# A change to a kernel

A Trainium2 kernel in Tile. Each change is traced through the code before it is run; then its result is given, and at the end why.

## The inputs

From the reference program:

~~~python
D_MODEL = 1024
BATCH = 1
SEQ = 512
DEPTH = 1
BRANCH_WIDTH = D_MODEL
N_BRANCH = 3
EPS = 1e-6
NEG_INF = -1e30
FORCED = 1e4
LRU_WIDTH = BRANCH_WIDTH
LRU_BLOCKS = 8
LRU_BLOCK = LRU_WIDTH // LRU_BLOCKS
CONV_WIDTH = 4
LRU_C = 8.0
NSA_HEADS = 16
NSA_KV_HEADS = 4
NSA_GROUP = NSA_HEADS // NSA_KV_HEADS
NSA_HEAD_DIM = BRANCH_WIDTH // NSA_HEADS
NSA_WIDTH = NSA_HEADS * NSA_HEAD_DIM
CMP_BLOCK = 32
CMP_STRIDE = 16
CMP_HIDDEN = 256
SLC_BLOCK = 64
SLC_TOP_N = 8
SLC_Q_BLOCK = 64
WINDOW = 256
Q_BLOCK = 128
GLA_HEADS = 4
GLA_KEY_WIDTH = D_MODEL // 2
GLA_VALUE_WIDTH = BRANCH_WIDTH
GLA_DK = GLA_KEY_WIDTH // GLA_HEADS
GLA_DV = GLA_VALUE_WIDTH // GLA_HEADS
GLA_GATE_RANK = 16
GLA_TAU = 16.0
GLA_CHUNK = 32
REL_BUCKETS = 32
REL_MAX_EXACT = 16
REL_MAX_DIST = 128
D_FF = -(-8 * D_MODEL // (3 * 256)) * 256
IN_WIDTH = sum(IN_SIZES)
DEPTH_2 = 2
N_MIXERS = 2
SSD_D_INNER = 2 * D_MODEL
SSD_HEAD_DIM = 64
SSD_N_HEADS = SSD_D_INNER // SSD_HEAD_DIM
SSD_N_GROUPS = 4
def setup_inputs(seed=0):
    out = dict(first_inputs(seed))
    for name, value in second_inputs(seed + 1).items():
        if name != "x":
            out[name + "_2"] = value
    return out
def setup_inputs(seed=0):
    import zlib
    import numpy as np
    out = dict(_drawn_inputs(seed))
    spreads = {}
    factors = {'lru_b_gates': 8.0,
     'ssd_conv_b_2': 8.0,
     'ssd_d_2': 8.0,
     'ssd_norm_w_2': 8.0,
     'moe_b_router_group_2': 8.0,
     'moe_b_router_expert_2': 7.078}
    for name, (base, spread) in spreads.items():
        noise = np.random.default_rng([zlib.crc32(name.encode()), seed]).standard_normal(out[name].shape)
        drawn = base * np.exp(spread * noise) if base else spread * noise
        out[name] = jnp.asarray(drawn.astype(out[name].dtype))
    for name, factor in factors.items():
        out[name] = (out[name] * factor).astype(out[name].dtype)
    return out
~~~

## The kernel

This version passes the check below. Parts that the changes do not touch are left out, as marked.

~~~python
import math
from contextlib import ExitStack
import numpy as np
import concourse.bass as bass
import concourse.tile as tile
from concourse import mybir
F = mybir.dt.float32
R = mybir.dt.float32r
BF = mybir.dt.bfloat16
I32 = mybir.dt.int32
U32 = mybir.dt.uint32
AF = mybir.ActivationFunctionType
OP = mybir.AluOpType
# ... lines 14 to 44 left out
    def tile(self, shape, dtype, **kw):
        n = int(np.prod(shape[1:]))
        v = self.t[:shape[0], self.at:self.at + n]
        self.at += n
        return v if len(shape) == 2 else v.rearrange("p (a b) -> p a b", b=shape[-1])
# ... lines 50 to 112 left out
class Base:
# ... lines 114 to 160 left out
    def split(self, raw, hi, lo):
        nc = self.nc
        nc.scalar.activation(hi, raw, AF.Copy)
        nc.vector.tensor_tensor(lo, raw, hi, op=OP.subtract)
# ... lines 165 to 171 left out
    def piece(self, segs, r0, kn):
# ... lines 173 to 175 left out
        for j, half in enumerate(self.wslot().half):
# ... lines 177 to 187 left out
            (self.second if j else nc.vector).tensor_tensor(lo[:, :, :o], t[:, :, :o], h, op=OP.subtract)
# ... lines 189 to 257 left out
    def split2(self, halves):
# ... lines 259 to 261 left out
        for j, (t, lo) in enumerate(halves):
            h = hi[:, 4 * j:4 * j + 4, :t.shape[2]]
            if self.late > 0:
                nc.scalar.activation(h, t, AF.Identity, bias=self.zero)
            else:
                nc.scalar.activation(h, t, AF.Copy)
            (nc.gpsimd if j or self.late > 0 else nc.vector).tensor_tensor(lo, t, h, op=OP.subtract)
# ... lines 269 to 310 left out
    def rsqrt(self, pool, ss, scale, eps, name, r=None):
        n = ss.shape[1]
        v = pool.tile([128, n], F, name=name + "v")
        self.nc.vector.tensor_scalar(v, ss, scale, eps, op0=OP.mult, op1=OP.add)
# ... lines 315 to 317 left out
    def softplus(self, pool, out, y, n, name):
# ... lines 319 to 322 left out
        nc.scalar.activation(z, ab, AF.Exp, scale=-1.0)
# ... lines 324 to 345 left out
    def transpose_split(self, src, hi, lo, t, res=False):
        nc = self.nc
        c = slice(128 * t, 128 * t + 128)
        for h in range(2):
# ... lines 350 to 358 left out
            nc.vector.tensor_tensor(L, v, H, op=OP.subtract)
class Block1:
# ... lines 361 to 405 left out
    def lru(self, hT, yd, side):
# ... lines 407 to 412 left out
        def conv(n, j, T, ps):
# ... lines 414 to 419 left out
            nc.scalar.activation(xc, ps, AF.Identity, bias=self.v_cb[:, n:n + 1], scale=cw(3))
            for w in (2, 1, 0):
                nc.vector.scalar_tensor_tensor(xc, xp[:, w:w + 512], cw(w), xc, op0=OP.mult, op1=OP.add)
            def gates():
                th = []
                for g in range(2):
# ... lines 426 to 428 left out
                    nc.scalar.activation(h, pg, AF.Tanh, bias=self.hbg[:, g * 8 + n:g * 8 + n + 1], scale=0.5)
                    th.append(h)
                t = t4[:, j]
                nc.scalar.activation(t, th[0], AF.Tanh, bias=self.m2sp[:, n:n + 1], scale=self.m2sp[:, n:n + 1])
                e = q.tile([128, 512], F, name="e")
                nc.scalar.activation(e, th[0], AF.Exp, bias=self.m4sp[:, n:n + 1], scale=self.m4sp[:, n:n + 1])
                r0 = q.tile([128, 512], F, name="r0", tag="r0")
                nc.vector.tensor_scalar(r0, e, 0.5, 0.5, op0=OP.mult, op1=OP.add)
                nc.vector.scalar_tensor_tensor(e, t, 1.0, r0, op0=OP.subtract, op1=OP.mult)
# ... lines 438 to 443 left out
        def gate(j, T, ps):
            v = T[3][:, j]
            nc.scalar.activation(v, ps, AF.Copy)
            def gelu():
# ... lines 448 to 450 left out
                nc.scalar.activation(s, s, AF.Tanh, scale=0.044715 * math.sqrt(2.0 / math.pi))
                nc.vector.scalar_tensor_tensor(v, s, 1.0, v, op0=OP.add, op1=OP.mult)
            later.append(gelu)
        def tail(n, T):
            t4, a4, u4, g4 = T
            nc.scalar.activation(t4, t4, AF.Sqrt, scale=-0.25)
# ... lines 457 to 491 left out
    def nsa_tables(self, st, q):
# ... lines 493 to 499 left out
        self.cb = p.tile([128, 16, 56], F, name="cb")
# ... lines 501 to 507 left out
        nc.vector.tensor_tensor(tb, tb, t31, op=OP.subtract)
# ... lines 509 to 512 left out
        nc.gpsimd.memset(self.cb[:, :, 0:15], 0.0)
        nc.gpsimd.memset(self.cb[:, :, 31:56], BIG)
        nc.vector.tensor_tensor(self.cb[:, :, 15:31], ps[:, :256].rearrange("p (c h) -> p h c", h=16),
                                self.cc("cmask")[:, None, :].to_broadcast([128, 16, 16]), op=OP.add)
    def nsa_skew(self):
# ... lines 518 to 522 left out
        nc.vector.tensor_copy(tb.rearrange("p (u h) -> p u h", h=16), self.ntb[:, None, :].to_broadcast([32, 8, 16]))
# ... lines 524 to 528 left out
        for u in range(8):
            nc.sync.dma_start(self.skew[:, 16 * u:16 * u + 16], rv[16 * u:16 * u + 16][:, None, :].to_broadcast([16, 16, 384]))
# ... lines 531 to 561 left out
    def cmp_hidden(self, ty):
# ... lines 563 to 567 left out
        for m in range(2):
# ... lines 569 to 576 left out
            s = q.tile([128, 124], F, name="cs")
# ... lines 578 to 580 left out
            nc.scalar.activation(s, s, AF.Tanh, scale=math.sqrt(2.0 / math.pi))
# ... lines 582 to 587 left out
    def cmp_out(self, ty):
# ... lines 589 to 591 left out
        if ty == 0:
# ... lines 593 to 599 left out
            for e in range(2):
                r = slice(64 * e, 64 * e + 64)
                nc.scalar.activation(self.kcH[r], z, AF.Copy)
                nc.vector.tensor_tensor(self.kcL[r, e::2], z[:, e::2], self.kcH[0:64, e::2], op=OP.subtract)
        else:
# ... lines 605 to 614 left out
            nc.vector.tensor_tensor(zl, z, zh, op=OP.subtract)
# ... lines 616 to 619 left out
    def nsa_q(self, g, x):
# ... lines 621 to 623 left out
        def ev(j, ps):
            for h in range(2):
                s = ps[64 * h:64 * h + 64]
                hi = Q[H, 2 * j + h]
                nc.scalar.activation(hi, s, AF.Copy, scale=0.125)
                nc.vector.scalar_tensor_tensor(Q[L, 2 * j + h], s, 0.125, hi, op0=OP.mult, op1=OP.subtract)
        yield from self.g_fm2([(self.a["w_in"][0], 2048 + 256 * g, 256)], x, ev)
    def nsa_kv(self, hf, x):
# ... lines 632 to 638 left out
        def ev_k(j, ps):
            for g in range(2):
# ... lines 641 to 644 left out
                nc.vector.tensor_tensor(KL[r, j], s, KH[r, j], op=OP.subtract)
                nc.scalar.activation(KH[64 - 64 * g:128 - 64 * g, j], s, AF.Copy)
        def ev_v(t, ps):
            v = ps[:, 0:256].rearrange("p (y g d) -> p y g d", y=2, g=2)
            for g in range(2):
                V = self.nV[2 * hf + g]
                nc.scalar.activation(V[:, t, :, 0:64], v[:, :, g], AF.Copy)
                nc.vector.tensor_tensor(V[:, t, :, 64:128], v[:, :, g], V[:, t, :, 0:64], op=OP.subtract)
        yield from self.g_fm2([(w_in, 3584 + o, 128), (w_in, 4096 + o, 128)], x, ev_k)
        yield from self.g_tm2([(w_in, 3840 + o, 128), (w_in, 4352 + o, 128)], x, ev_v)
    def nsa_gates(self, x):
        nc, w_in = self.nc, self.a["w_in"][0]
        def ev(j, ps):
            gt = self.cq.tile([48, 512], F, name="gt")
            nc.scalar.activation(gt, ps[0:48], AF.Tanh, scale=0.5)
# ... lines 660 to 671 left out
    def nsa_cmp(self, g):
        nc, sp = self.nc, self.nsp
        Q = self.nQ[g]
        pc = self.mm("pc", "lg")
        pcv = pc.rearrange("p (b h c) -> p b h c", b=4, h=4)
# ... lines 677 to 683 left out
        for b in range(4):
            nc.vector.tensor_tensor(C[:, b], pcv[:, b], self.cb[:, 4 * g:4 * g + 4, 24 - 8 * b:56 - 8 * b], op=OP.add)
# ... lines 686 to 688 left out
        nc.vector.tensor_tensor(Cf, Cf, m[:, :, None].to_broadcast([128, 16, 32]), op=OP.subtract)
        nc.scalar.activation(Cf, Cf, AF.Exp)
# ... lines 691 to 695 left out
        nc.vector.tensor_tensor(lv, lv, self.cc("cvalid")[:, :, None].to_broadcast([128, 4, 4]), op=OP.mult)
        nc.gpsimd.tensor_tensor(Cf, Cf, l[:, :, None].to_broadcast([128, 16, 32]), op=OP.mult)
        return C
    def nsa_a(self, g, b, ty, out):
# ... lines 700 to 712 left out
        for h in range(4):
# ... lines 714 to 723 left out
            nc.vector.tensor_tensor_reduce(out=s, in0=ps[:, at:at + n], in1=self.ring[h][:, o:o + n], scale=1.0,
                                           scalar=-3.0e38, op0=OP.add, op1=OP.max, accum_out=M[:, h:h + 1])
            S.append(s)
            if h % 2:
                m = slice(h - 1, h + 1)
                nc.vector.tensor_scalar(M[:, m], M[:, m], -1.0, None, op0=OP.mult)
                for i in (h - 1, h):
                    nc.scalar.activation(S[i], S[i], AF.Exp, bias=M[:, i:i + 1], accum_out=L[:, i:i + 1])
# ... lines 732 to 785 left out
    def nsa(self, x, yd, fills):
# ... lines 787 to 790 left out
        bias = self.in_slot("nsa_bias", 5, [128, 4, 256], F, 10240)
# ... lines 792 to 795 left out
        for n, (g, b, ty) in enumerate(steps):
# ... lines 797 to 802 left out
            if n < 31:
                if n % 8 == 1 and g < 3:
                    self.nsa_bias(g + 1, lambda h: bias[:, h])
                if n % 8 == 7:
                    fill.flush()
                    for h in range(4):
                        (nc.scalar.copy if h % 2 else nc.gpsimd.tensor_copy)(self.ring[h][:, 256:512], bias[:, h])
# ... lines 810 to 837 left out
    def gla_project(self, h, x, p):
# ... lines 839 to 843 left out
        def ev_qk(j, ps):
            nc.scalar.activation(qk[:, j], ps, AF.Copy, scale=(128.0 ** -0.5, 1.0)[j])
        def ev_v(t, ps):
            nc.scalar.activation(v[:, t], ps[:, :256], AF.Copy)
        def ev_og(t, ps):
            o = og[:, t]
            nc.scalar.activation(o, ps[:, :256], AF.Tanh, scale=0.5)
# ... lines 851 to 854 left out
    def gla_head(self, h, yd):
# ... lines 856 to 862 left out
        nc.scalar.activation(la, pg, AF.Abs, bias=self.v_ba[:, h:h + 1])
        nc.scalar.activation(la, la, AF.Exp, scale=-1.0)
        nc.scalar.activation(la, la, AF.Ln, bias=1.0)
        m = q.tile([128, 512], F, name="lm")
        nc.vector.tensor_scalar(m, pg, self.v_ba[:, h:h + 1], 0.0, op0=OP.add, op1=OP.min)
        nc.vector.tensor_tensor(la, m, la, op=OP.subtract)
# ... lines 869 to 883 left out
        nc.vector.tensor_tensor(kE.rearrange("p (n i) -> p n i", i=32), ge[:, :, None].to_broadcast([128, 16, 32]),
                                Gc, op=OP.subtract)
        nc.scalar.activation(kE, kE, AF.Exp, scale=1.0 / 16.0)
        nc.vector.tensor_tensor(kE, kE, qk[:, 1], op=OP.mult)
        yield
        nc.gpsimd.tensor_tensor(kD.rearrange("p (n i) -> p n i", i=128),
                                ge[:, 3:16:4][:, :, None].to_broadcast([128, 4, 128]),
                                G.rearrange("p (n i) -> p n i", i=128), op=OP.subtract)
        at = self.mm("at", "lg")
        for c in range(4):
            E = self.E[c % 2]
            for m_ in range(4):
                i = 4 * c + m_
                nc.scalar.activation(E[:, m_, 32 * m_:], G[:, 128 * c + 32 * m_:128 * c + 128], AF.Exp,
                                     scale=1.0 / 16.0, bias=gn[:, i:i + 1])
            qv = q.tile([128, 4, 128], F, name="qv")
            nc.vector.tensor_tensor(qv, E, qk[:, 0, 128 * c:128 * c + 128][:, None, :].to_broadcast([128, 4, 128]),
# ... lines 901 to 906 left out
            if c == 0:
                nc.scalar.activation(kD, kD, AF.Exp, scale=1.0 / 16.0)
                nc.gpsimd.tensor_tensor(kD, kD, qk[:, 1], op=OP.mult)
                nc.scalar.activation(qG, G, AF.Exp, scale=1.0 / 16.0)
                nc.gpsimd.tensor_tensor(qG, qG, qk[:, 0], op=OP.mult)
                eg = q.tile([128, 4], F, name="eg")
                nc.scalar.activation(eg, ge[:, 3:16:4], AF.Exp, scale=1.0 / 16.0)
        aT = q.tile([128, 4, 128], F, name="aT")
        nc.vector.tensor_tensor(aT, at.rearrange("p (c q) -> p c q", c=4),
                                self.cc("le")[:, None, :].to_broadcast([128, 4, 128]), op=OP.mult)
# ... lines 917 to 967 left out
    def merge_gates(self, hT, b, p, th, lin, cols, keep=None):
        nc = self.nc
        for c in range(1024 // cols):
            def ev(j, ps):
                t = p.tile([128, 512], F, name="mth", bufs=2 if keep else 8)
                nc.scalar.activation(t, ps, AF.Tanh, scale=0.5)
# ... lines 974 to 979 left out
    def merge_branch(self, b, yd, acc, p, th, mh):
# ... lines 981 to 987 left out
        for c in range(2):
            def ev(j, ps):
# ... lines 990 to 996 left out
                if b == 2:
                    hi, lo = mh[0][:, 4 * c + j], mh[1][:, 4 * c + j]
                    nc.scalar.activation(hi, o, AF.Copy, scale=0.5)
                    nc.vector.scalar_tensor_tensor(lo, o, 0.5, hi, op0=OP.mult, op1=OP.subtract)
# ... lines 1001 to 1035 left out
    def ffn(self, hT, x1):
# ... lines 1037 to 1039 left out
        with ExitStack() as s2:
# ... lines 1041 to 1044 left out
            for part, (c0, c1) in enumerate(((0, 6), (6, 11))):
                H = {}
                for c in range(c0, c1):
                    sg = [None] * 2
                    def ev(j, ps):
                        if j < 2:
                            sg[j] = p.tile([128, 512], F, name="sg", bufs=4)
                            nc.scalar.activation(sg[j], ps, AF.Tanh, scale=0.5)
                            nc.vector.scalar_tensor_tensor(sg[j], sg[j], 1.0, ps, op0=OP.add, op1=OP.mult)
                        else:
# ... lines 1055 to 1058 left out
                            nc.scalar.activation(hi, t, AF.Copy, scale=0.5)
                            nc.vector.scalar_tensor_tensor(lo, t, 0.5, hi, op0=OP.mult, op1=OP.subtract)
# ... lines 1061 to 1131 left out
                        self.ntp = self.pool(s3, "nsat", bufs=2)
                        self.nsp = self.pool(s3, "nsas", side="right")
                        proj = self.gla_project(0, x, gh)
                        self.nsa(x, yd[1], [
                            ([self.nsa_q(2, x)], 4),
                            ([self.nsa_kv(1, x)], 8),
                            ([self.nsa_q(3, x), part(proj, 4)], 8),
                            ([proj], 8)])
                    self.order = range(5)
                    sr.close()
                    gh = [gh, self.pool(s2, "glah1", bufs=1)]
                    self.gp2 = self.pool(s2, "gla2", bufs=1)
                    self.gp3 = self.pool(s2, "gla3", bufs=2)
                    self.gla_setup(self.gp2)
                    tp = self.pool(sr, "mth", side="right")
                    rest = self.gla(x, yd[2], lambda h: self.gla_project(h, x, gh[h % 2]),
                                    self.merge_gates(hT, 1, tp, th, self.g_fm2, 256))
                    rest.flush()
                sb.close()
                self.banks(s1, mm=4)
                with ExitStack() as s2:
                    mp = self.pool(s2, "mrg1")
                    mh = [mp.tile([128, 8, 512], R, name=f"mh{i}") for i in range(2)]
                    with ExitStack() as s3:
                        p = self.pool(s3, "mrg2", bufs=1)
                        acc = p.tile([128, 8, 512], F, name="macc")
                        for b in (1, 0, 2):
                            if b == 0:
                                th = [tp.tile([128, 512], F, name="mth", bufs=8) for _ in range(8)]
                                for j, t in enumerate(th):
                                    nc.sync.dma_start(t, td[j])
                            elif b == 2:
                                th = []
                                for _ in self.merge_gates(hT, b, tp, th, self.g_fm, 512):
                                    pass
                            self.merge_branch(b, yd[b], acc, p, th, mh)
                    sr.close()
                    self.xres = self.pool(st, "xres", side="right")
                    x1 = self.xres.tile([128, 4, D], F, name="x1")
                    self.x = x1
                    self.moe_setup()
                    self.block1_out(mh, x1, hT)
                self.ffn(hT, x1)
class Block2:
    ALPHA = 4.0 ** 0.25
    def ln_stats(self, p, x, t, sums, j, out=(None, None)):
        nc = self.nc
        nm = p.tile([128, 1], F, name="lnm", bufs=4) if out[0] is None else out[0]
        nc.vector.tensor_tensor(nm, sums[:, 0:1], sums[:, 1:2], op=OP.add)
        nc.vector.tensor_scalar(nm, nm, -1.0 / D, None, op0=OP.mult)
        ss = p.tile([128, 1], F, name="lnss", bufs=4)
        nc.scalar.activation(j, x[:, t], AF.Square, bias=nm, accum_out=ss)
        return nm, self.rsqrt(p, ss, 1.0 / D, 1e-5, "ln", out[1])
    def ln_apply(self, x, t, stats, g, b, y):
        nc = self.nc
        nm, r = stats
        nc.vector.scalar_tensor_tensor(y, x[:, t], nm, g, op0=OP.add, op1=OP.mult)
        nc.vector.scalar_tensor_tensor(x[:, t], y, r, b, op0=OP.mult, op1=OP.add)
    def bc_row(self, t, ap):
        self.nc.sync.dma_start(t, bass.AP(tensor=ap.tensor, offset=ap.offset, ap=[[0, 128], [1, t.shape[1]]]))
    def ssd(self, x):
        nc, a, tc = self.nc, self.a, self.tc
        w = a["ssd_w_in_2"][0]
        with ExitStack() as st:
            self.banks(st, mm=4)
            xT = self.stage_in("xTs")
            q = self.pool(st, "ssd2", bufs=2)
            p = self.pool(st, "ssd3")
            s1 = st.enter_context(ExitStack())
            q1 = self.pool(s1, "ssd1", bufs=2)
            for t in range(4):
                self.transpose_split(x[:, t], xT[0], xT[1], t)
            hw = self.load_cols(p, [a["ssd_conv_w_2"][0].rearrange("w (k p) -> (w k) p", p=128),
                                    a["ssd_conv_b_2"].rearrange("a (k p) -> (a k) p", p=128)],
                                q1.tile([128, 128], F, name="cbm"), "vec2")
            nc.vector.tensor_scalar(hw, hw, 0.5, None, op0=OP.mult)
            dtb = self.row(p, a["ssd_dt_bias_2"][0], 32, "dtb")
            ar = self.row(p, a["ssd_a_log_2"][0], 32, "alog")
            dr = self.row(p, a["ssd_d_2"][0], 32, "dskip")
            nc.scalar.activation(ar, ar, AF.Exp)
            xx = lambda k: (xT[0][:, k], xT[1][:, k])
            dt_ = p.tile([128, 4, 32], F, name="dt")
            dte = p.tile([128, 4, 32], F, name="dte")
            cs = p.tile([128, 4, 32], F, name="cs")
            ecs = p.tile([128, 4, 32], F, name="ecs")
            cd = p.tile([128, 4, 32], F, name="cd")
            csd = tc.dram_tile([32, 512], F, name="csd")
            def ev_dt(j, ps):
                z = Scratch(q.tile([128, 2048], F, name="dtz", tag="xsT"))
                r = z.tile([32, 512], F)
                nc.scalar.activation(r, ps[:32], AF.Copy)
                pt = self.tp()
                for c in range(4):
                    nc.tensor.transpose(pt[:, 32 * c:32 * c + 32], r[:, 128 * c:128 * c + 128], self.ident[:32, :32])
                y = z.tile([128, 4, 32], F)
                nc.vector.tensor_tensor(y, pt[:, :128].rearrange("p (c e) -> p c e", c=4),
                                        dtb[:, None, :].to_broadcast([128, 4, 32]), op=OP.add)
                fl = lambda v: v.rearrange("p c e -> p (c e)")
                self.softplus(z, fl(dt_), fl(y), 128, "dts")
                da = z.tile([128, 4, 32], F)
                nc.vector.scalar_tensor_tensor(da, dt_, -1.0, ar[:, None, :].to_broadcast([128, 4, 32]),
                                               op0=OP.mult, op1=OP.mult)
                pc = self.tp()
                nc.tensor.matmul(pc[:, 0:128], lhsT=self.cc("le"), rhs=fl(da), start=True, stop=True)
                nc.tensor.matmul(pc[:, 128:256], lhsT=self.ones512, rhs=fl(da), start=True, stop=True)
                nc.vector.tensor_copy(fl(cs), pc[:, 0:128])
                nc.scalar.activation(fl(ecs), pc[:, 0:128], AF.Exp)
                nc.scalar.activation(fl(cd), pc[:, 128:256], AF.Exp)
                nc.vector.tensor_tensor(fl(dte), pc[:, 128:256], fl(cs), op=OP.subtract)
                nc.scalar.activation(fl(dte), fl(dte), AF.Exp)
                pr = self.tp()
                for c in range(4):
                    nc.tensor.matmul(pr[:32, 128 * c:128 * c + 128], lhsT=da[:, c], rhs=self.cc("le"),
                                     start=True, stop=True)
                nc.vector.tensor_copy(r, pr[:32])
                nc.sync.dma_start(csd, r)
            self.lin_fm([(w, 5120, 32)], xx, ev_dt)
            def conv(n, ps, out):
                xp = q1.tile([128, 515], F, name="xp")
                nc.gpsimd.memset(xp[:, :3], 0.0)
                nc.scalar.activation(xp[:, 3:], ps, AF.Copy)
                cw = lambda i: hw[:, i * 24 + n:i * 24 + n + 1]
                xc = q1.tile([128, 512], F, name="xc")
                nc.scalar.activation(xc, ps, AF.Identity, bias=hw[:, 96 + n:97 + n], scale=cw(3))
                for i in (2, 1, 0):
                    nc.vector.scalar_tensor_tensor(xc, xp[:, i:i + 512], cw(i), xc, op0=OP.mult, op1=OP.add)
                nc.scalar.activation(xp[:, :512], xc, AF.Tanh)
                nc.vector.scalar_tensor_tensor(out, xp[:, :512], 1.0, xc, op0=OP.add, op1=OP.mult)
            sums = p.tile([128, 4, 2], F, name="lnsum")
            B = [None] * 5
            bc = lambda v: v[:, :, None].to_broadcast([128, 8, 64])
            e8 = lambda v: v.rearrange("p (e d) -> p e d", e=8)
            def project(g):
                xsT = q.tile([128, 4, 512], F, name="xsT", tag="xsT")
                BT = q1.tile([128, 512], F, name="BT")
                CT = q1.tile([128, 512], F, name="CT")
                Bt = q1.tile([128, 4, 128], F, name="Bt")
                B[g] = xsT, BT, CT, Bt
                def ev_bc(j, ps):
                    conv(16 + 4 * j + g, ps, (BT, CT)[j])
                def ev_x(j, ps):
                    conv(4 * g + j, ps, xsT[:, j])
                yield from self.g_fm([(w, 4096 + 128 * g, 128), (w, 4608 + 128 * g, 128)], xx, ev_bc)
                yield from self.g_fm([(w, 2048 + 512 * g, 512)], xx, ev_x)
                pt = self.tp()
                for c in range(4):
                    nc.tensor.transpose(pt[:, 128 * c:128 * c + 128], BT[:, 128 * c:128 * c + 128], self.ident)
                nc.scalar.activation(Bt, pt.rearrange("p (c n) -> p c n", c=4), AF.Copy)
            def prep(g, c):
                xsT, BT, CT, Bt = B[g]
                hs = slice(8 * g, 8 * g + 8)
                cl = slice(128 * c, 128 * c + 128)
                csB = q.tile([128, 8, 128], F, name="csB", tag="csB")
# ... lines 1285 to 1293 stand in the diff
                xs = q1.tile([128, 512], F, name="xs")
                nc.scalar.activation(xs, px, AF.Copy)
                pcb = self.tp()
# ... lines 1297 to 1303 stand in the diff
                nc.gpsimd.tensor_tensor(e8(t), e8(xs), bc(dr[:, hs]), op=OP.mult)
                if c < 3:
                    nc.gpsimd.tensor_tensor(e8(xs), e8(xr), bc(dte[:, c, hs]), op=OP.mult)
                return csB, xs, xr, t
            def main(g, c, pre, state, y):
                xsT, BT, CT, Bt = B[g]
                csB, xs, xr, t = pre
                hs = slice(8 * g, 8 * g + 8)
                cl = slice(128 * c, 128 * c + 128)
                sn = None
                if c < 3:
                    pS = self.tp("pS")
                    nc.tensor.matmul(pS, lhsT=Bt[:, c], rhs=xs, start=True, stop=True)
                    sn = q1.tile([128, 512], F, name="state")
                    if c:
                        nc.gpsimd.tensor_tensor(e8(sn), e8(state), bc(cd[:, c, hs]), op=OP.mult)
                        nc.vector.tensor_tensor(sn, sn, pS, op=OP.add)
                    else:
                        nc.vector.tensor_copy(sn, pS)
                if c:
                    yo = self.acc("yo")
                    nc.tensor.matmul(yo, lhsT=CT[:, cl], rhs=state, start=True, stop=True)
                    nc.vector.tensor_tensor(e8(y[:, c]), e8(yo), bc(ecs[:, c, hs]), op=OP.mult)
                    nc.gpsimd.tensor_tensor(t, t, y[:, c], op=OP.add)
                yd = self.acc("yd")
                for e in range(8):
                    nc.tensor.matmul(yd[:, 64 * e:64 * e + 64], lhsT=csB[:, e], rhs=xr[:, 64 * e:64 * e + 64],
                                     start=True, stop=True)
                nc.vector.tensor_tensor(y[:, c], yd, t, op=OP.add)
                return sn
            yh, yl = (self.in_slot(n, 5 + i, [128, 4, 512], R) for i, n in enumerate(("ssd_yh", "ssd_yl")))
            def zgate(g, y):
                nwr = q.tile([128, 512], F, name="nwr", bufs=1)
                self.bc_row(nwr, a["ssd_norm_w_2"][0, 512 * g:512 * g + 512])
                def ev_z(t, ps):
                    z = q.tile([128, 512], F, name="zt", tag="zt", bufs=1)
                    nc.scalar.activation(z, ps, AF.Tanh, scale=0.5)
                    nc.vector.scalar_tensor_tensor(z, z, 1.0, ps, op0=OP.add, op1=OP.mult)
                    nc.vector.scalar_tensor_tensor(y[:, t], y[:, t], 0.5, z, op0=OP.mult, op1=OP.mult)
                    ss = q.tile([128, 1], F, name="yss", bufs=4)
                    nc.scalar.activation(z, y[:, t], AF.Square, accum_out=ss)
                    r = self.rsqrt(q, ss, 1.0 / 512.0, 1e-5, "yr")
                    nc.vector.scalar_tensor_tensor(y[:, t], y[:, t], r, nwr, op0=OP.mult, op1=OP.mult)
                yield from self.g_tm([(w, 512 * g, 512)], xx, ev_z)
            def finish(g, y):
                for t in range(4):
                    c = slice(128 * t, 128 * t + 128)
                    pt = self.tp()
                    for j in range(4):
                        nc.tensor.transpose(pt[:, 128 * j:128 * j + 128], y[:, t, 128 * j:128 * j + 128], self.ident)
                    v = pt.rearrange("p (j t) -> p j t", j=4)
                    nc.scalar.activation(yh[:, :, c], v, AF.Copy)
                    nc.vector.tensor_tensor(yl[:, :, c], v, yh[:, :, c], op=OP.subtract)
            def out_proj(g):
                def ev_o(t, h, ps):
                    xv = x[:, t, 512 * h:512 * h + 512]
                    if g < 3:
                        nc.vector.scalar_tensor_tensor(xv, xv, 1.0 if g else self.ALPHA, ps, op0=OP.mult, op1=OP.add)
                        return
                    nc.vector.scalar_tensor_tensor(xv, xv, 1.0, ps, op0=OP.mult, op1=OP.add, accum_out=sums[:, t, h:h + 1])
                yield from self.g_out(a["ssd_w_out_2"][0], lambda k: (yh[:, k], yl[:, k]), ev_o, wrow=512 * g)
            fill = Fill()
            for _ in project(0):
                pass
            y = None
            for g in range(4):
                pre = prep(g, 0)
                if g < 3:
                    fill.add(project(g + 1))
                if g:
                    if g < 3:
                        fill.step(4)
                    finish(g - 1, y)
                    if g < 3:
                        fill.step(4)
                    fill.add(out_proj(g - 1))
                y = q.tile([128, 4, 512], F, name="ssy", bufs=1)
                fill.add(zgate(g, y))
                total = (12 if g < 3 else 0) + (8 if g else 0) - (8 if 0 < g < 3 else 0) + 4
                state = None
# ... lines 1384 to 1398 left out
class Attn:
    def rope_tables(self, p, q):
# ... lines 1401 to 1410 left out
        nc.vector.tensor_scalar(k, k, magic, None, op0=OP.subtract)
# ... lines 1412 to 1421 left out
        nc.scalar.activation(cos, ang, AF.Sin, scale=0.5)
# ... lines 1423 to 1447 left out
    def att(self, x):
        nc, a = self.nc, self.a
        w = a["attn_w_qkv_2"][0]
        with ExitStack() as st:
# ... lines 1452 to 1458 left out
            pc = self.pool(s1, "att4")
            self.ca = pc.tile([128, c.shape[1]], F, name="catt")
            nc.sync.dma_start(self.ca, c)
            cos, sin = self.rope_tables(pc, p2)
# ... lines 1463 to 1496 left out
            bc = lambda v: v[:, :, None].to_broadcast([128, 8, 64])
# ... lines 1498 to 1535 left out
    def att_qk(self, g, w, xx, cos, sin):
        nc, p2 = self.nc, self.ap2
        mask = [(i + 8) % 16 if i < 16 else i for i in range(32)]
        for which, name in enumerate(("qT", "kT")):
            dst = self.aT[g][name] = self.ap1.tile([128, 4, 512], F, name=name, tag=name)
            for half in range(2):
                def ev(j, ps):
                    d = dst[:, 2 * half + j]
                    s = p2.tile([128, 512], F, name="rs", tag="rs")
                    nc.scalar.activation(s, ps, AF.Copy, scale=(0.125, 1.0)[which])
# ... lines 1546 to 1569 left out
    def att_a(self, g, i, par, ML, S=None):
# ... lines 1571 to 1580 left out
        for h0 in range(0, 4, per):
# ... lines 1582 to 1587 left out
            for hh in range(per):
                h = 2 * (h0 + hh) + par
                c = slice(N * hh, N * hh + N)
                nc.vector.tensor_tensor_reduce(out=s[:, c], in0=ps[:, c], in1=mk, scale=1.0, scalar=-3.0e38,
# ... lines 1592 to 1595 left out
        for h in out:
            nc.scalar.activation(out[h], out[h], AF.Exp, bias=nm[:, h // 2:h // 2 + 1], accum_out=ML[:, i, 1, h:h + 1])
# ... lines 1598 to 1620 left out
    def att_weights(self, p, ML):
# ... lines 1622 to 1634 left out
        for g in range(3):
            nc.vector.tensor_tensor(f[:, g], ml[g][:, :, 0], mx, op=OP.subtract)
        nc.scalar.activation(f, f, AF.Exp)
# ... lines 1638 to 1650 left out
class Moe:
    CAP = 64
    def moe_setup(self):
        nc, a, p = self.nc, self.a, self.xres
        self.routers = []
        with ExitStack() as st:
# ... lines 1657 to 1659 left out
            for i in range(2):
# ... lines 1661 to 1668 left out
                col = lambda n: gb[:, 16 * i + 8 * n:16 * i + 8 * n + 8][:, :, None].to_broadcast([128, 8, 40])
# ... lines 1670 to 1690 left out
        nc.gpsimd.tensor_tensor(self.lt16[:, 0], self.cc("le"), self.ident, op=OP.subtract)
# ... lines 1692 to 1730 left out
    def route_tile(self, x, i, t, pl, p, y):
# ... lines 1732 to 1742 left out
        tt(w[:, 0:32], self.cc("egrp"), ix[:, 0, 0:1].to_broadcast([128, 32]), op=OP.not_equal)
# ... lines 1744 to 1746 left out
        tt(self.ohs[:, t], self.cc("sio")[:, None, 0:32].to_broadcast([128, 2, 32]),
           ix[:, 1, 0:2][:, :, None].to_broadcast([128, 2, 32]), op=OP.is_equal)
# ... lines 1749 to 1752 left out
        nc.scalar.activation(z, x[:, t].rearrange("p (f k) -> p k f", k=8), AF.Identity, bias=m, scale=r)
        nc.scalar.activation(X[:, 0], z, AF.Copy)
        tt(X[:, 1], z, X[:, 0], op=OP.subtract)
# ... lines 1756 to 1763 left out
    def one_hot(self, t, e):
        self.nc.vector.tensor_tensor(self.OH[:, t].rearrange("p (e s) -> p e s", e=4),
                                     self.cc("sio1")[:, None, :].to_broadcast([128, 4, 64]),
                                     self.pos[:, t, e:e + 4][:, :, None].to_broadcast([128, 4, 64]), op=OP.is_equal)
    def moe_gates(self, p):
# ... lines 1769 to 1772 left out
        nc.vector.tensor_tensor(w, self.rL[:, :, 0:4], g8[:, :, 0:1].to_broadcast([128, 4, 4]), op=OP.subtract)
        nc.scalar.activation(w, w, AF.Exp)
        nc.vector.tensor_reduce(gs, w, axis=AX.X, op=OP.add)
        nc.vector.tensor_tensor(ex, e8[:, :, 1], e8[:, :, 0], op=OP.subtract)
        nc.scalar.activation(ex, ex, AF.Exp)
# ... lines 1778 to 1781 left out
    def moe_values(self, p, keep):
        nc = self.nc
        pt = nc.gpsimd.tensor_tensor
        b32 = lambda v: v[:, :, None].to_broadcast([128, 4, 32])
# ... lines 1786 to 1792 left out
        pt(self.val[:, :, :, 2], ga, self.val[:, :, :, 1], op=OP.subtract)
        self.val2 = keep.tile([128, 4, 2, 4], R, name="val2")
        for k in range(2):
# ... lines 1796 to 1798 left out
            pt(self.val2[:, :, k, 2], self.gate[k], self.val2[:, :, k, 1], op=OP.subtract)
    def moe_spill(self, keep, p):
        nc = self.nc
        tt, ts, stt = nc.vector.tensor_tensor, nc.vector.tensor_scalar, nc.vector.scalar_tensor_tensor
        pc = self.tp("pc")
        for t in range(4):
            nc.tensor.matmul(pc[:, 0:32], lhsT=self.lt16[:, 1], rhs=self.O[:, t], start=(t == 0), stop=(t == 3))
        nc.vector.tensor_copy(self.cnt, pc[:, 0:32])
# ... lines 1807 to 1817 left out
        tt(st, end, nb, op=OP.subtract)
# ... lines 1819 to 1822 left out
        tt(key, self.pos, st[:, None, :].to_broadcast([128, 4, 32]), op=OP.add)
        ts(ge, self.pos, 64.0, None, op0=OP.is_gt)
        stt(key, key, far, ge, op0=OP.add, op1=OP.mult)
        ts(key, key, far, None, op0=OP.subtract)
# ... lines 1827 to 1831 left out
        tt(cmp, end[:, None, :].to_broadcast([128, 16, 32]), self.cc("sio")[:, 0:16][:, :, None].to_broadcast([128, 16, 32]),
# ... lines 1833 to 1883 left out
    def experts_mid(self, ps, n=2):
# ... lines 1885 to 1888 left out
        nc.scalar.activation(th, g, AF.Tanh, scale=0.5)
# ... lines 1890 to 1899 left out
    def experts_down(self, piece, H, gate, n=2, between=lambda: None):
        nc = self.nc
        r = slice(0, 64 * n)
        py = [self.mm("py0"), self.mm("py1")]
# ... lines 1904 to 1914 left out
        for c in range(2):
            s = slice(512 * c, 512 * c + 512)
            nc.scalar.activation(yy[r, 0, s], py[c][r], AF.Copy, scale=gate)
            nc.vector.scalar_tensor_tensor(yy[r, 1, s], py[c][r], gate, yy[r, 0, s], op0=OP.mult, op1=OP.subtract)
# ... lines 1919 to 1945 left out
    def moe_overflow(self, i, x, X2, wg, wu, wd):
        nc, tc, q = self.nc, self.tc, self.mq
        n = nc.values_load(self.etab[0:1, 16:17], min_val=0, max_val=15)
        with tc.For_i(0, n) as j:
# ... lines 1950 to 1953 left out
            for k in range(2):
                nc.vector.tensor_tensor(eq[k], self.cc("sio")[:, None, :].to_broadcast([128, 4, 64]),
                                        self.rk[k][:, :, None].to_broadcast([128, 4, 64]), op=OP.is_equal)
                nc.vector.tensor_scalar(self.rk[k], self.rk[k], 64.0, None, op0=OP.subtract)
            nc.vector.tensor_tensor(OH, eq[0], eq[1], op=OP.add)
            XG = q.tile([128, 8, 256], F, name="XG", bufs=2)
            for k in range(8):
# ... lines 1961 to 1965 left out
                nc.scalar.activation(XG[:, k, 0:64], ps[:, 0:64], AF.Identity, bias=self.gcol[:, i, 1, k:k + 1],
                                     scale=self.gcol[:, i, 0, k:k + 1])
# ... lines 1968 to 1999 left out
    def gathered(self, i, xg, k, ps):
        self.nc.scalar.activation(xg[:, k], ps, AF.Identity, bias=self.gcol[:, i, 1, k:k + 1], scale=self.gcol[:, i, 0, k:k + 1])
# ... lines 2002 to 2033 left out
    def norm_start(self):
        self.lnst2 = self.mq.tile([128, 4, 2], F, name="lnst2")
        self.nc.vector.scalar_tensor_tensor(self.lnst2, self.tok[:, None, 0:2].to_broadcast([128, 4, 2]), 0.0, self.lnst,
# ... lines 2037 to 2160 left out
~~~

## The check

Each version is built for the chip and then run in the instruction-level simulator with its race detector on. The run must end, and the outputs must be finite and agree with the reference within bounds. A version can fail by a data race, a semaphore race, a deadlock, NaN or inf, wrong values, a read of memory that it has not written, or a refusal by the build. The simulator fills memory that was never written with NaN and refuses most reads of bytes that still belong to an earlier tile. Tile gives a tile its slot at its first write; tiles of one tag take their slots in the order in which the code first writes them, while other ready work may be reordered; a deadlock over slots is found when the kernel is built. The race detector takes semaphore waits and drains, with what follows from them, as order. Queue order serves between TensorE's matmuls and transposes, except in the row-tile case below; on another engine it does not order a compute instruction's write after an earlier compute instruction's read, whatever the distance. It also counts as data races, when nothing orders them, two engines on one PSUM bank and 32-partition quadrant, reads included; two matmuls from different row tiles of one tiling mode into one bank and quadrant; and two Pool instructions in which different Q7 cores both read or both write the same 16 partitions, the cores being counted from each operand's start partition. A wait on an engine's compute instruction covers its earlier compute instructions. Most reads of SBUF or PSUM bytes last written under another tensor's name are refused, padding included.

## Change 1, to the kernel above

~~~diff
--- before.py
+++ after.py
@@ -1285,9 +1285,8 @@
                 src = csd[8 * g:8 * g + 8, cl]
                 nc.sync.dma_start(csB, bass.AP(tensor=src.tensor, offset=src.offset, ap=[[0, 128], [512, 8], [1, 128]]))
                 for e in range(8):
-                    nc.vector.tensor_scalar(csB[:, e], csB[:, e], cs[:, c, 8 * g + e:8 * g + e + 1], 0.0,
-                                            op0=OP.subtract, op1=OP.min)
-                nc.scalar.activation(csB, csB, AF.Exp)
+                    nc.scalar.activation(csB[:, e], csB[:, e], AF.Relu, bias=cs[:, c, 8 * g + e:8 * g + e + 1], scale=-1.0)
+                nc.scalar.activation(csB, csB, AF.Exp, scale=-1.0)
                 px = self.tp()
                 for j in range(4):
                     nc.tensor.transpose(px[:, 128 * j:128 * j + 128], xsT[:, j, cl], self.ident)
@@ -1297,7 +1296,7 @@
                 nc.tensor.matmul(pcb[:, :128], lhsT=BT[:, cl], rhs=CT[:, cl], start=True, stop=True)
                 cb = q1.tile([128, 128], F, name="cbm")
                 nc.vector.tensor_tensor(cb, pcb[:, :128], self.cc("le"), op=OP.mult)
-                nc.gpsimd.tensor_tensor(csB, csB, cb[:, None, :].to_broadcast([128, 8, 128]), op=OP.mult)
+                nc.vector.tensor_tensor(csB, csB, cb[:, None, :].to_broadcast([128, 8, 128]), op=OP.mult)
                 xr = q1.tile([128, 512], F, name="xr")
                 nc.vector.tensor_tensor(e8(xr), e8(xs), bc(dt_[:, c, hs]), op=OP.mult)
                 t = q1.tile([128, 512], F, name="xd")
~~~

### Trace

1. The diff, hunk by hunk.
   - Hunk 1, in `prep(g, c)`: eight `nc.vector.tensor_scalar` on `csB[:, e]` (subtract `cs` column, then min 0.0) become eight `nc.scalar.activation(..., AF.Relu, bias=cs[...], scale=-1.0)`, in place. The `AF.Exp` over the whole of `csB` gains `scale=-1.0`. Touches `csB` [128, 8, 128] F, tag "csB", and `cs` [128, 4, 32].
   - Hunk 2: the product of `csB` and the broadcast `cb` moves from `nc.gpsimd` to `nc.vector`, same operands. Touches `csB` and `cb` (tag "cbm").

2. Algebra of hunk 1. The old value per element is min(csB - cs, 0), then exp of it. ACTIVATE computes func(scale*in + bias), as the Trainium skill's ScalarE page states, so the new value is Relu(-csB + cs) = max(cs - csB, 0). The Exp with `scale=-1.0` gives exp(-max(cs - csB, 0)) = exp(min(csB - cs, 0)). Is the sign of the bias right? The bias is `+cs` and the input is negated, so the argument is cs - csB, the negative of the old difference. The two forms are identical.

3. Numbers by hand. `da` is -dt*exp(a), so `cs` is a negative running sum. Take cs at key = -2 and csB at query = -5: old min(-3, 0) = -3; new Relu(5 - 2) = 3, Exp of -3. With the query earlier, csB = -1: old min(1, 0) = 0; new Relu(1 - 2) = 0, Exp gives 1, then the mask in `cb` (product with "le") zeroes it. No overflow arises because the exponent is never positive. The difference of two fp32 values is rounded once in either form; scale -1 is exact. A Relu result of zero, negated, is -0, and exp of zero is 1 by the special results.

4. Indices. For g=0, c=0, e=0 the bias is `cs[:, 0, 0:1]`, shape [128, 1]; for g=1, c=2, e=3 it is `cs[:, 2, 11:12]`; for g=3, c=3, e=7 it is `cs[:, 3, 31:32]`, the last of 32 columns. The output slice `csB[:, e]` is [128, 128]. The bias is an fp32 per-partition SBUF pointer, the form already used as `bias=hw[:, 96 + n:97 + n]`. Legal.

5. Who writes `cs` before it is read? `nc.vector.tensor_copy(fl(cs), pc[:, 0:128])` in `ev_dt`, run by `self.lin_fm([(w, 5120, 32)], xx, ev_dt)` ahead of every `prep`. All 128 columns are written. The reader is now ScalarE where it was VectorE, so a cross-engine wait is needed. `cs` is a Tile tile and the bias is an operand, so Tile tracks it as read. No raw semaphore or critical section surrounds these lines.

6. Order on `csB`. The DMA writes it, eight Relus each read and write a 128-column slice, the Exp reads and writes the whole, and VectorE multiplies. Could the same-engine Relu to Exp read be stale? The Trainium skill's VectorE page warns that same-engine read-after-write needs a semaphore; Tile traces RAW and emits the waits, as it does for the passing in-place pair `nc.scalar.activation(la, la, ...)`. The DMA reads `csd` through a hand-built `bass.AP` on `src.tensor`; that line is unchanged, with the same partitions, steps and writer `nc.sync.dma_start(csd, r)`.

7. Activation function. Relu is in every table set as filler, according to the Trainium skill's ScalarE page, so the back end has a table for it. Is Relu implemented by the simulator? No printed line uses Relu; Abs, Identity, Square and Copy are used. Nothing printed rules Relu out, and it is a listed member.

8. Hunk 2 operands. `csB` is [128, 8, 128] contiguous in SBUF; `cb[:, None, :].to_broadcast([128, 8, 128])` is a step-0 middle dimension, a form VectorE already takes at `self.cc("le")[:, None, :].to_broadcast(...)`. Both inputs start at partition 0, so the differing-quadrant hang does not apply. The in-place output covers exactly the input, and `tensor_tensor` has no 2-port mode that would split it. `cb` is written by VectorE in the line before; Tile traces that RAW as well. GpSimd no longer touches `csB`.

9. Slots. No tile is added, resized or renamed. The first write of `csB` is still the DMA, that of `cb` still the mask product, and `xr`, `t` keep their order. The readers that release `cb` and `csB` change engine: `cb`'s last reader is VectorE, `csB`'s stays the TensorE matmul `lhsT=csB[:, e]` in `main`. Does a slot cycle form? The moved multiply depends only on `csB` after Exp and on `cb`, both produced earlier in the same `prep`, with no dependence on anything later on VectorE. It closes.

10. Forecast. The riskiest new access is the ScalarE read of `cs` as bias, closed by the traced copy `nc.vector.tensor_copy(fl(cs), pc[:, 0:128])` before any `prep`. The algebra holds, so a pass is expected, with the residual doubt resting on Relu support.

Verdict before the run: it passes the check (chance of passing: 93 in 100).

### Result

The version passed the check. It also gave the right result on a Trainium2 chip.

## Why change 1 passed

A near version produced NaN or inf:

~~~text
NonfiniteError: dt.float32@csB_11036_set+640:[[1024, 128], [1, 128]]_acted has 2348 nonfinite elements, 14.3310546875%
~~~

From that version to this one:

~~~diff
--- before.py
+++ after.py
@@ -1213,5 +1213,5 @@
             dt_ = p.tile([128, 4, 32], F, name="dt")
             dte = p.tile([128, 4, 32], F, name="dte")
-            ncs = p.tile([128, 4, 32], F, name="ncs")
+            cs = p.tile([128, 4, 32], F, name="cs")
             ecs = p.tile([128, 4, 32], F, name="ecs")
             cd = p.tile([128, 4, 32], F, name="cd")
@@ -1235,8 +1235,8 @@
                 nc.tensor.matmul(pc[:, 0:128], lhsT=self.cc("le"), rhs=fl(da), start=True, stop=True)
                 nc.tensor.matmul(pc[:, 128:256], lhsT=self.ones512, rhs=fl(da), start=True, stop=True)
-                nc.vector.tensor_scalar(fl(ncs), pc[:, 0:128], -1.0, None, op0=OP.mult)
+                nc.vector.tensor_copy(fl(cs), pc[:, 0:128])
                 nc.scalar.activation(fl(ecs), pc[:, 0:128], AF.Exp)
                 nc.scalar.activation(fl(cd), pc[:, 128:256], AF.Exp)
-                nc.vector.tensor_tensor(fl(dte), pc[:, 128:256], fl(ncs), op=OP.add)
+                nc.vector.tensor_tensor(fl(dte), pc[:, 128:256], fl(cs), op=OP.subtract)
                 nc.scalar.activation(fl(dte), fl(dte), AF.Exp)
                 pr = self.tp()
@@ -1286,5 +1286,6 @@
                 nc.sync.dma_start(csB, bass.AP(tensor=src.tensor, offset=src.offset, ap=[[0, 128], [512, 8], [1, 128]]))
                 for e in range(8):
-                    nc.scalar.activation(csB[:, e], csB[:, e], AF.Exp, bias=ncs[:, c, 8 * g + e:8 * g + e + 1])
+                    nc.scalar.activation(csB[:, e], csB[:, e], AF.Relu, bias=cs[:, c, 8 * g + e:8 * g + e + 1], scale=-1.0)
+                nc.scalar.activation(csB, csB, AF.Exp, scale=-1.0)
                 px = self.tp()
                 for j in range(4):
@@ -1296,5 +1297,5 @@
                 cb = q1.tile([128, 128], F, name="cbm")
                 nc.vector.tensor_tensor(cb, pcb[:, :128], self.cc("le"), op=OP.mult)
-                nc.vector.scalar_tensor_tensor(csB, csB, 1.0, cb[:, None, :].to_broadcast([128, 8, 128]), op0=OP.min, op1=OP.mult)
+                nc.vector.tensor_tensor(csB, csB, cb[:, None, :].to_broadcast([128, 8, 128]), op=OP.mult)
                 xr = q1.tile([128, 512], F, name="xr")
                 nc.vector.tensor_tensor(e8(xr), e8(xs), bc(dt_[:, c, hs]), op=OP.mult)
~~~

The danger is an exponential of a positive difference. `da` is negative, so the running sum `cs` falls with position. Where the query is earlier than the key, `csB` minus `cs` is positive and can be large. The mask product with `self.cc("le")` removes those entries only after the exponential.

The change computes `AF.Relu` with `scale=-1.0` and bias `cs`, which is max(cs - csB, 0), and then `AF.Exp, scale=-1.0`. The exponent is therefore min(csB - cs, 0), exactly the clamp of the removed `op1=OP.min`, and the result never exceeds 1.

The near version ran `AF.Exp` with bias `ncs` and no clamp, and applied `op0=OP.min` with 1.0 only afterwards. The message names `csB` at offset 640, which is 5 × 128, so slice e = 5, with 2348 of 128 × 128 = 16384 elements nonfinite, or 14.33%. That is fewer than the 8128 entries on the earlier-query side. The later min would turn an inf into 1 and the mask would zero it, but the simulator refused the exponential's own output. The deciding rule, that a nonfinite intermediate fails, comes from the check and the message. The algebra comes from the code and from func(scale * in + bias) on the Trainium skill's ScalarE page.

The trace in hindsight. The forecast was right. Steps 2 and 3 decided it: the rewritten pair equals the old clamp, and "the exponent is never positive" is what the near version violates. Step 9 has one false clause, "The readers that release `cb` and `csB` change engine": only the last reader of `cb` moves, from GpSimd to VectorE, while that of `csB` is the TensorE matmul `lhsT=csB[:, e]` in both versions, as the same step then says. Step 7 left Relu support in the simulator open, since the kernel before the change prints no Relu. The pass settles that, and the chip run settles it for the hardware.

To carry over. When a clamp ahead of an exponential is rewritten or moved, check that the exponent is still bounded before `AF.Exp` on the entries that a later mask discards, because this check refuses a nonfinite intermediate even where a later min and mask would remove it.
